# A change to a kernel

A Trainium2 kernel in raw Bass. Each change is traced through the code before it is run; then its result is given, and at the end why.

## The inputs

From the reference program:

~~~python
D_MODEL = 1024
BATCH = 1
SEQ = 256
DEPTH = 2
N_MIXERS = 2
N_EVEN = (DEPTH + 1) // 2
N_ODD = DEPTH // 2
N_MOD = 6
POOL_WINDOWS = (2, 4, 8, 16)
N_POOL_GROUPS = len(POOL_WINDOWS)
POOL_GROUP_DIM = D_MODEL // N_POOL_GROUPS
N_HEADS = 8
HEAD_DIM = D_MODEL // (2 * N_HEADS)
V_HEAD_DIM = 2 * HEAD_DIM
LAMBDA_VEC_INIT_STD = 0.1
N_BUCKETS = 32
MAX_DISTANCE = 128
Q_BLOCK = 128
D_FF = ((8 * D_MODEL // 3 + 255) // 256) * 256
N_EXPERTS = 8
TOP_K = 2
D_FF_EXPERT = 7 * D_MODEL // 2
EPS = 1e-6
kernel_name = "hybrid_pool_diffattn_moe_trunk"
_drawn_inputs = setup_inputs
def setup_inputs(seed: int = 0) -> dict:
    key = jax.random.key(seed)
    ks = jax.random.split(key, 17)
    f32 = jnp.float32
    D = D_MODEL
    nrm = lambda k, shape, fan_in: jax.random.normal(k, shape, f32) * (fan_in ** -0.5)
    return {
        "x": jax.random.normal(ks[0], (BATCH, SEQ, D), f32),
        "c": jax.random.normal(ks[1], (BATCH, D), f32),
        "w_mod": nrm(ks[2], (DEPTH, D, N_MOD * D), D) * 0.5,
        "b_mod": 0.01 * jax.random.normal(ks[3], (DEPTH, N_MOD * D), f32),
        "norm_g": 1.0 + 0.05 * jax.random.normal(ks[4], (DEPTH, 4, D), f32),
        "pool_w": nrm(ks[5], (N_EVEN, N_POOL_GROUPS, POOL_GROUP_DIM, POOL_GROUP_DIM), POOL_GROUP_DIM),
        "pool_scale": 1.0 + 0.1 * jax.random.normal(ks[6], (N_EVEN, D), f32),
        "w_qkv": nrm(ks[7], (N_ODD, D, 3 * D), D),
        "w_o": nrm(ks[8], (N_ODD, D, D), D),
        "subln_g": 1.0 + 0.05 * jax.random.normal(ks[9], (N_ODD, V_HEAD_DIM), f32),
        "lambda_vecs": LAMBDA_VEC_INIT_STD * jax.random.normal(ks[10], (N_ODD, 4, HEAD_DIM), f32),
        "rel_bias": 0.5 * jax.random.normal(ks[11], (N_BUCKETS, N_HEADS), f32),
        "ffn_w_gu": nrm(ks[12], (N_EVEN, D, 2 * D_FF), D),
        "ffn_w_down": nrm(ks[13], (N_EVEN, D_FF, D), D_FF),
        "w_router": nrm(ks[14], (N_ODD, D, N_EXPERTS), D),
        "moe_w_gu": nrm(ks[15], (N_ODD, N_EXPERTS, D, 2 * D_FF_EXPERT), D),
        "moe_w_down": nrm(ks[16], (N_ODD, N_EXPERTS, D_FF_EXPERT, D), D_FF_EXPERT),
    }
def setup_inputs(seed=0):
    import zlib
    import numpy as np
    out = dict(_drawn_inputs(seed))
    spreads = {}
    factors = {}
    for name, (base, spread) in spreads.items():
        noise = np.random.default_rng([zlib.crc32(name.encode()), seed]).standard_normal(out[name].shape)
        drawn = base * np.exp(spread * noise) if base else spread * noise
        out[name] = __import__('jax').numpy.asarray(drawn.astype(out[name].dtype))
    for name, factor in factors.items():
        out[name] = (out[name] * factor).astype(out[name].dtype)
    return out
~~~

## The kernel

This version passes the check below. Parts that the changes do not touch are left out, as marked.

~~~python
import math
from contextlib import ExitStack
import numpy as np
import concourse.bass as bass
from concourse import mybir
from concourse.alu_op_type import AluOpType as ALU
ACT = mybir.ActivationFunctionType
AX_X = mybir.AxisListType.X
F32 = mybir.dt.float32
F32R = mybir.dt.float32r
BF16 = mybir.dt.bfloat16
I32 = mybir.dt.int32
U32 = mybir.dt.uint32
P = 128
D = 1024
S = 256
T = S // P
KC = D // P
# ... lines 19 to 26 left out
NE = 8
# ... lines 28 to 31 left out
SPL = 3
UNIT = 2048
# ... lines 34 to 36 left out
NCE = FE // FCE
# ... lines 38 to 52 left out
R_QKV, Q_QKV = R_LAST_DOWN + 1, Q_LAST_DOWN + 1
R_GROUP = [R_QKV + 2 * g + sum(len(m) for m in QKV_MODS[:g]) for g in range(6)]
R_WO, Q_WO = R_GROUP[5] + 2, Q_QKV + 12
R_MOE, Q_MOE = R_WO + 4, Q_WO + 4
STEP = 6
EXPERT_UNITS = STEP * NCE
# ... lines 59 to 99 left out
def build_trunk(nc, x, c, w_mod, b_mod, norm_g, pool_w, pool_scale, w_qkv, w_o, subln_g, lambda_vecs,
# ... lines 101 to 105 left out
    with ExitStack() as ctx:
        def sb(name, shape, dt=F32):
            return ctx.enter_context(nc.sbuf_tensor(name, shape, dt))
        def sem(name):
            return ctx.enter_context(nc.semaphore(name))
# ... lines 111 to 113 left out
        raw = sb("raw", [P, RAW, UNIT])
        whi = sb("whi", [P, SPL, UNIT], F32R)
        wlo = sb("wlo", [P, SPL, UNIT], F32R)
        xs = sb("xs", [P, T, D])
        hs = sb("hs", [P, T, D])
        thi = sb("thi", [P, UNIT], F32R)
        tlo = sb("tlo", [P, UNIT], F32R)
        ahi = sb("ahi", [P, 512], F32R)
# ... lines 122 to 136 left out
        posm = sb("posm", [P, T, NE])
# ... lines 138 to 146 left out
        ident, ones, before, slots, reverse = (consts[:, i, :] for i in range(5))
        thi3 = thi[:, :].rearrange("p (k s) -> p k s", k=KC)
        tlo3 = tlo[:, :].rearrange("p (k s) -> p k s", k=KC)
        ghi = thi[:, 0:D].rearrange("p (k s) -> p k s", k=KC)
        glo = tlo[:, 0:D].rearrange("p (k s) -> p k s", k=KC)
        sg = tmp[:, 0:512]
        actf = tmp[:, 512:1024]
        sel = tmp[:, 1024:1280].rearrange("p (t s) -> p t s", t=T)
# ... lines 155 to 165 left out
        top_idx = sb("top_idx", [P, T, 8], U32)
        sb("pad1", [P, 28])
        before_experts = ExitStack()
        rows = early("rows", [P, 7, D])
        scr = early("scr", [P, 6 * D])
        ysb = early("ysb", [P, T, D])
        gain = early("gain", [P, 2, D])
        before_experts.close()
        whx0 = sb("whx0", [P, UNIT], F32R)
        wlx0 = sb("wlx0", [P, UNIT], F32R)
        sb("row4", [P, D])
# ... lines 177 to 185 stand in the diff
        m_lo = [wlo[:, (Q_WO + i) % SPL, :] for i in range(SPL)] + [wlx0[:, :], wlx1[:, :], wlx2[:, :]]
        pool_m = scr[:, 0:4 * 384].rearrange("p (g s) -> p g s", g=4)
        poolw = scr[:, 1536:3584].rearrange("p (g c e) -> p g c e", g=4, c=2)
        onehot = scr[0:N_BUCKETS, 3584:3840]
        relb = scr[0:N_BUCKETS, 3840:3848]
        bias_row = scr[0:NH, 3848:3848 + S + P]
        lamv = scr[:, 4352:4608].rearrange("p (v d) -> p v d", v=4)
        lamj = scr[:, 4608:4672]
        bias_rev = scr[:, 4096:6144].rearrange("p (h k) -> p h k", h=NH)
        mcol = scr[0:9 * KC, 4672:4672 + P]
        gate_bias = scr[0:1, 4800:4800 + D]
        hv = tmp[:, 0:UNIT]
# ... lines 198 to 200 left out
        ht32 = scr[:, 0:2048].rearrange("p (k s) -> p k s", k=KC)
        moe_out = scr[:, 2048:4096].rearrange("p (t d) -> p t d", t=T)
        y_e = scr[:, 4096:5120]
        hg = hs[:, 0, :]
        pooled_t = ysb[:, :, :].rearrange("p t (k s) -> p (t k) s", s=S)
        bias_t = ysb[:, :, :].rearrange("p t (k s) -> p (t k) s", s=S)
        att_s = [tmp[:, 768 * b:768 * b + 768].rearrange("p (c k) -> p c k", c=2) for b in range(3)]
        att_at = [gain[:, 0, 384 * b:384 * b + 384] for b in range(2)]
        junk = gain[:, 0, 768:1024].rearrange("p (t e) -> p t e", t=T)
        ps = ctx.enter_context(nc.psum_tensor("ps", [P, 8, 512], F32))
        def bank(b, n=512):
            return ps[:, b, 0:n]
# ... lines 213 to 218 stand in the diff
        unit_used = sem("unit_used")
        x_loaded = sem("x_loaded")
        c_loaded = sem("c_loaded")
        consts_loaded = sem("consts_loaded")
        more_consts_loaded = sem("more_consts_loaded")
        pool_loaded = [sem(f"pool_loaded{i}") for i in range(2)]
        small_loaded = sem("small_loaded")
        lam_loaded = sem("lam_loaded")
        subln_loaded = sem("subln_loaded")
        wr_loaded = sem("wr_loaded")
        scale_loaded = sem("scale_loaded")
# ... lines 230 to 258 left out
        h_ready = sem("h_ready")
        ht_ps = sem("ht_ps")
        ht_hi = sem("ht_hi")
        ht_lo = sem("ht_lo")
        ht32_ready = sem("ht32_ready")
# ... lines 264 to 280 left out
        qkv_ready = sem("qkv_ready")
        sc_ps = sem("sc_ps")
        sc_max = sem("sc_max")
        sc_exp = sem("sc_exp")
        att_ready = sem("att_ready")
        at_ps = sem("at_ps")
        at_ready = sem("at_ready")
        o_ps = sem("o_ps")
        o_ready = sem("o_ready")
        on_ready = sem("on_ready")
        ot_ps = sem("ot_ps")
        ot_hi = sem("ot_hi")
# ... lines 293 to 299 stand in the diff
        top_ready = sem("top_ready")
        e2_ready = sem("e2_ready")
        mask_ready = sem("mask_ready")
        pos_ps = sem("pos_ps")
        route_ready = sem("route_ready")
        over_ready = sem("over_ready")
        sel_ready = sem("sel_ready")
        selg_ready = sem("selg_ready")
        moe_cleared = sem("moe_cleared")
        acc_cleared = sem("acc_cleared")
        h_stored = sem("h_stored")
        plan_ps = sem("plan_ps")
# ... lines 312 to 320 left out
        g_ps = sem("g_ps")
        g_hi = sem("g_hi")
        g_lo = sem("g_lo")
# ... lines 324 to 334 left out
        def _(sp):
# ... lines 336 to 349 left out
            def gu_unit(w, width, chunk, kh):
                def halves(dst):
                    v = dst.rearrange("p (k g j) -> p k g j", k=4, g=2)
                    src = w.rearrange("(k p) f -> p k f", p=P)
                    for g in range(2):
                        yield v[:, :, g, :], src[:, kh * 4:kh * 4 + 4, bass.ds(chunk * FC + g * width, FC)]
# ... lines 356 to 361 left out
            def col_unit(w, col, kh):
                def halves(dst):
                    v = dst.rearrange("p (k j) -> p k j", k=4)
                    src = w.rearrange("(k p) f -> p k f", p=P)
                    for i in range(2):
                        yield v[:, 2 * i:2 * i + 2, :], src[:, kh * 4 + 2 * i:kh * 4 + 2 * i + 2, col:col + 512]
# ... lines 368 to 389 left out
            for g in range(6):
                for kh in range(2):
                    load(R_GROUP[g] + kh, 0, col_unit(w_qkv[0], QKV_ORDER[g] * 512, kh))
# ... lines 393 to 396 left out
            def experts(ps_no):
                base = R_MOE + ps_no * NE * EXPERT_UNITS
                def gate_up(e, c, m, rounds):
                    for g in range(2):
                        for kh in range(2):
                            load(base + m + 2 * g + kh, rounds, col_unit(moe_w_gu[0, e], g * FE + c * FCE, kh))
# ... lines 403 to 430 left out
        def _(pool):
# ... lines 432 to 502 left out
            pool.wait_ge(h_ready, 4 * T)
            pool.dma_start(h_dram.rearrange("(t p) d -> p t d", p=P), hs[:, :, :]).then_inc(h_stored, 16)
            pool.wait_ge(h_stored, 16)
            pool.wait_ge(acc_cleared, 64)
            def experts(ps_no):
                j0, b0 = ps_no * NE, ps_no * (NE - 1)
                def gather(e):
                    pool.wait_ge(g_ps, 2 * (j0 + e))
                    pool.wait_ge(index_ready, j0 + e + 1)
                    pool.indirect_dma_start(hg, None, h_dram, bass.IndirectOffsetOnAxis(ap=from_token[:, 0:1], axis=0)).then_inc(gathered, 16)
                def scatter(e):
# ... lines 514 to 516 left out
                    pool.wait_ge(y_ready, 2 * (j0 + e) + 2)
                    pool.indirect_dma_start(acc_dram[ps_no], bass.IndirectOffsetOnAxis(ap=to_token[:, 0:1], axis=0), y_e, None,
                                            compute_op=ALU.add).then_inc(scattered, 16)
                if ps_no:
                    gather(0)
                gather(1)
                for e in range(1, NE - 1):
                    scatter(e - 1)
                    gather(e + 1)
# ... lines 526 to 528 left out
                if ps_no:
                    pool.wait_ge(g_ps, 2 * (j0 + NE))
                    dst = hs[:, :, :]
# ... lines 532 to 538 left out
        def _(act):
            def high(r, q, rounds=0, qo=0):
                act.wait_ge(raw_loaded[r % RAW], 32 * (r // RAW + 1) + 32 * rounds)
                if q >= SPL - 1:
                    act.wait_ge(unit_used, max(q - SPL + 1, 1) + qo)
                act.activation(whi[:, q % SPL, :], raw[:, r % RAW, :], ACT.Copy).then_inc(hi_ready, 1)
# ... lines 545 to 552 left out
            def normalize(i):
                for t in range(T):
                    act.wait_ge(rstd_ready, 4 * i + t + 1)
                    act.activation(hs[:, t, :], xs[:, t, :], ACT.Copy, scale=rstd[:, 4 * i + t:4 * i + t + 1]).then_inc(h_ready, 1)
            def square_mixed():
                for t in range(T):
                    act.wait_ge(mix_ps, t + 1)
                    act.activation(hs[:, t, :].rearrange("p (h d) -> p h d", h=2), ps[:, 4 + 2 * t:6 + 2 * t, :],
# ... lines 561 to 570 left out
            act.activation(bias_row[:, 0:S], ps[0:NH, 5, 0:S], ACT.Copy, scale=HD ** 0.5).then_inc(dist_ready, 1)
# ... lines 572 to 577 left out
            for b in range(4):
                act.wait_ge(pooled_ps, b + 1)
                for k in (2 * b, 2 * b + 1):
                    act.activation(pooled_t[:, k, :], ps[:, 4 + b, (k % 2) * S:(k % 2) * S + S], ACT.Copy,
# ... lines 582 to 586 left out
            def modulate(b):
                act.wait_ge(ht_ps, b + 1)
# ... lines 589 to 591 left out
            def high_modulated(b):
                act.wait_ge(ht_v, 2 * b + 2)
                act.activation(thi[:, 512 * b:512 * b + 512], hv[:, 512 * b:512 * b + 512], ACT.Copy).then_inc(ht_hi, 1)
# ... lines 595 to 599 left out
            def ffn_act(s):
                act.wait_ge(unit_used, 3 * s + 2)
# ... lines 602 to 604 left out
                act.activation(ahi[:, :], actf, ACT.Copy).then_inc(f_ahi, 1)
# ... lines 606 to 614 left out
            def modulate_tile(t, b):
                act.wait_ge(ht_ps, 4 + 2 * t + b + 1)
# ... lines 617 to 620 left out
                act.activation(thi3[:, 4 * b:4 * b + 4, t * P:t * P + P], hv3[:, 4 * b:4 * b + 4, t * P:t * P + P],
                               ACT.Copy).then_inc(ht_hi, 1)
            for t in range(T):
                if t == 0:
                    act.wait_ge(down_ps, 1)
                else:
                    act.wait_ge(unit_used, Q_QKV)
                act.activation(hs[:, t, :].rearrange("p (h d) -> p h d", h=2), ps[:, 4 + 2 * t:6 + 2 * t, :],
# ... lines 629 to 636 left out
            def copy_bias(b):
                act.wait_ge(bias_ps, b + 1)
                act.copy(bias_t[:, 2 * b:2 * b + 2, :], bank(b).rearrange("p (h k) -> p h k", h=2)).then_inc(bias_ready, 1)
            def qkv_out(g):
                act.wait_ge(unit_used, Q_QKV + 2 * g + 2)
# ... lines 642 to 658 left out
            def project_high(u):
                act.wait_ge(raw_loaded[(R_WO + u) % RAW], 32 * ((R_WO + u) // RAW + 1))
                if u:
                    act.wait_ge(unit_used, Q_WO - 3 + u)
                act.activation(o_hi[u], raw[:, (R_WO + u) % RAW, :], ACT.Copy).then_inc(hi_ready, 1)
# ... lines 664 to 675 left out
            def at_copy(h):
                act.wait_ge(at_ps, h + 1)
                act.copy(att_at[h % 2], bank(4, 384)).then_inc(at_ready, 1)
            def o_copy(h):
                act.wait_ge(o_ps, h + 1)
                for t in range(T):
                    act.activation(hs[:, t, h * P:h * P + P], ps[:, VALUE_BANK[h], t * P:t * P + P], ACT.Copy,
# ... lines 683 to 694 left out
            def turned_heads(b):
                act.wait_ge(ot_ps, b + 1)
                act.activation(thi[:, 512 * b:512 * b + 512], turned_bank(b), ACT.Copy, scale=subln[:, 1:2]).then_inc(ot_hi, 1)
# ... lines 698 to 708 left out
            def square_projected(t):
                if t == 0:
                    act.wait_ge(wo_ps, 1)
                else:
                    act.wait_ge(unit_used, Q_MOE)
                act.activation(hs[:, t, :].rearrange("p (h d) -> p h d", h=2), ps[:, 4 + 2 * t:6 + 2 * t, :],
# ... lines 715 to 719 left out
            def turned(t, b):
                act.wait_ge(ht_ps, 4 * 2 + 2 * t + b + 1)
                act.copy(ht32[:, 4 * b:4 * b + 4, t * P:t * P + P],
                         bank(2 * t + b).rearrange("p (k s) -> p k s", k=4)).then_inc(ht32_ready, 1)
            def expert_high(ps_no, m, e=0):
                r, q = R_MOE + ps_no * NE * EXPERT_UNITS + m, Q_MOE + ps_no * NE * EXPERT_UNITS + m
                act.wait_ge(raw_loaded[r % RAW], 32 * (r // RAW + 1) + 32 * (EXPERT_UNITS // RAW) * e)
                if ps_no == 0 and m < SPL:
                    act.wait_ge(unit_used, q - SPL + 1)
                elif ps_no or m >= MRING:
                    act.wait_ge(unit_used, q - MRING + 1 + EXPERT_UNITS * e)
                elif m < MRING - 1:
                    act.wait_ge(h_ready, 4 * T)
                else:
                    act.wait_ge(lg_ps, 1)
                act.activation(m_hi[m % MRING], raw[:, r % RAW, :], ACT.Copy).then_inc(hi_ready, 1)
            square_projected(0)
            square_sum(0)
# ... lines 738 to 746 stand in the diff
            act.wait_ge(top_ready, 1)
            act.activation(w2[:, 0:2], diff, ACT.Exp).then_inc(e2_ready, 1)
            act.preload_act_table(ACT.Silu)
            def experts(ps_no):
                q0, j0, n0 = Q_MOE + ps_no * NE * EXPERT_UNITS, ps_no * NE, ps_no * NE * NCE
                b0 = ps_no * (NE - 1)
                def gathered_high(j):
                    for b in range(2):
                        act.wait_ge(g_ps, 2 * j + b + 1)
                        act.activation(thi[:, 512 * b:512 * b + 512], bank(2 + b), ACT.Copy).then_inc(g_hi, 1)
                def act_high(n):
                    act.wait_ge(e_at, n + 1)
                    act.activation(ahi[:, :], bank(6), ACT.Copy).then_inc(e_ahi, 1)
                def silu(c, used):
                    act.wait_ge(unit_used, used)
                    act.activation(sg, bank(2 * (c % 2)), ACT.Silu).then_inc(e_sg, 1)
                def expert(e, first, last):
                    for c in range(NCE):
# ... lines 765 to 773 left out
                        if c == 3 and last:
                            act.wait_ge(selt_ps, ps_no + 1)
                            act.copy(selg_t, bank(7, S)).then_inc(selt_ready, 1)
                        for i in range(1, min(more, PRE)):
                            expert_high(ps_no, ahead + i, e)
                        if c == NCE - 2 and not last:
                            gathered_high(e + j0 + 1)
                        for i in range(PRE, more):
                            expert_high(ps_no, ahead + i, e)
                    act.wait_ge(unit_used, q0 + EXPERT_UNITS * (e + 1) + (0 if last else PRE))
                    if last or ps_no or not first:
                        act.wait_ge(scattered, 16 * (b0 + e))
                    if not last:
                        act.wait_ge(plan_moved, 2 * (b0 + e + 1))
                    for b in range(2):
                        act.activation(y_e[:, 512 * b:512 * b + 512], bank(4 + b), ACT.Copy,
                                       scale=1.0 if last else slot_gate[:, 0:1]).then_inc(y_ready, 1)
                if ps_no:
                    for m in range(MRING):
                        expert_high(ps_no, m)
# ... lines 794 to 799 stand in the diff
                for m in range(MRING + 1, MRING + PRE):
                    expert_high(ps_no, m)
                expert(0, True, False)
                with act.Fori(1, NE - 1) as e:
                    expert(e, False, False)
                expert(NE - 1, False, True)
            experts(0)
            act.wait_ge(route_ready, 1)
            over = act.value_load(flag[0:1, 0:1], min_val=0, max_val=1)
            with act.If(over > 0):
                experts(1)
            for t in range(T):
                act.wait_ge(gated, T * 3 + t + 1)
                act.activation(hs[:, t, :], moe_out[:, t, :], ACT.Square, scale=D ** -0.5,
                               accum_out=ss[:, 14 + t:15 + t]).then_inc(ss_ready, 1)
        @block.vector
        def _(dve):
# ... lines 817 to 821 left out
            def low(r, q, rounds=0, qo=0):
                dve.wait_ge(hi_ready, q + 1 + qo)
                dve.tensor_tensor(wlo[:, q % SPL, :], raw[:, r % RAW, :], whi[:, q % SPL, :].bitcast(F32),
                                  ALU.subtract).then_inc(unit_done, 1)
            def low_from(dst, src, hi_part, sem_out):
                dve.tensor_tensor(dst, src, hi_part.bitcast(F32), ALU.subtract).then_inc(sem_out, 1)
# ... lines 828 to 925 left out
            for b in range(4):
                dve.wait_ge(ht_hi, b + 1)
                low_from(tlo[:, 512 * b:512 * b + 512], hv[:, 512 * b:512 * b + 512], thi[:, 512 * b:512 * b + 512], ht_lo)
# ... lines 929 to 931 left out
            link(dve.tensor_tensor(lam[:, 0:1], lam[:, 3:4], lam[:, 2:3], ALU.subtract))
# ... lines 933 to 937 left out
            def ffn_act(s):
# ... lines 939 to 943 left out
                low_from(alo[:, :], actf, ahi[:, :], f_alo)
# ... lines 945 to 960 left out
            for t in range(T):
                rs = inverse_root(2, t)
                dve.wait_ge(x_done, T + t + 1)
                dve.tensor_scalar(hs[:, t, :], xs[:, t, :], rs, None, ALU.mult).then_inc(h_ready, 1)
            for t in range(T):
                for b in range(2):
                    dve.wait_ge(ht_hi, 4 + 2 * t + b + 1)
                    part = (slice(None), slice(4 * b, 4 * b + 4), slice(t * P, t * P + P))
                    low_from(tlo3[part], hv3[part], thi3[part], ht_lo)
# ... lines 970 to 978 left out
            def project_low(u):
                dve.wait_ge(hi_ready, Q_WO + u + 1)
                x, y = raw[:, (R_WO + u) % RAW, :], o_hi[u].bitcast(F32)
                if u:
                    dve.tensor_tensor(o_lo[u], x, y, ALU.subtract).then_inc(unit_done, 1)
                    return
                for out, a, b in ((o_lo[0][:, 0:D], 0, D), (ahi[:, :], D, D + 512), (alo[:, :], D + 512, UNIT)):
                    ins = dve.tensor_tensor(out, x[:, a:b], y[:, a:b], ALU.subtract)
# ... lines 987 to 1012 left out
            def head_square(h):
# ... lines 1014 to 1016 left out
                for t in range(T):
                    o = hs[:, t, h * P:h * P + P]
# ... lines 1019 to 1024 left out
            def head_norm(pair):
                dve.wait_ge(orstd_ready, pair + 1)
                for h in (2 * pair, 2 * pair + 1):
                    for t in range(T):
                        o = hs[:, t, h * P:h * P + P]
# ... lines 1030 to 1047 left out
            def turned_low(b):
                dve.wait_ge(ot_hi, b + 1)
                dve.scalar_tensor_tensor(tlo[:, 512 * b:512 * b + 512], turned_bank(b), subln[:, 1:2],
                                         thi[:, 512 * b:512 * b + 512].bitcast(F32), ALU.mult, ALU.subtract).then_inc(ot_lo, 1)
# ... lines 1052 to 1072 left out
            def expert_low(ps_no, m, e=0):
                r, q = R_MOE + ps_no * NE * EXPERT_UNITS + m, Q_MOE + ps_no * NE * EXPERT_UNITS + m
                dve.wait_ge(hi_ready, q + 1 + EXPERT_UNITS * e)
                dve.tensor_tensor(m_lo[m % MRING], raw[:, r % RAW, :], m_hi[m % MRING].bitcast(F32),
                                  ALU.subtract).then_inc(unit_done, 1)
            dve.wait_ge(row_done, done_rank(1, 4))
            dve.wait_ge(shift_done, done_rank(1, 3))
            for t in range(T):
                residual_tile(1, 2, t, 2 * T, Y2[t])
                dve.wait_ge(x_done, 2 * T + t + 1)
                dve.tensor_tensor(hs[:, t, :], xs[:, t, :], rows[:, ROW[1][4], :], ALU.mult).then_inc(scaled, 1)
                dve.wait_ge(rstd_ready, X3[t] + 1)
                dve.wait_ge(scaled, t + 1)
# ... lines 1086 to 1093 stand in the diff
                ins = dve.max(top[:, t, :], logits[:, t, :])
            link(ins)
            for t in range(T):
                ins = dve.max_index(top_idx[:, t, :], top[:, t, :], logits[:, t, :])
            link(ins)
            link(dve.tensor_copy(idx_f, top_idx[:, :, :]))
            for i in range(2):
                for t in range(T):
                    ins = dve.tensor_scalar(oh[i][:, t, :], slots[:, 0:NE], idx_f[:, t, i:i + 1], None, ALU.is_equal)
            link(ins)
            dve.tensor_tensor(mask_b[:, :, :], oh[0], oh[1], ALU.add).then_inc(mask_ready, 1)
            link(dve.tensor_tensor(mask, oh[0], oh[1], ALU.add))
            dve.wait_ge(pos_ps, 1)
            link(dve.scalar_tensor_tensor(posm[:, :, :], bank(5, 16).rearrange("p (t e) -> p t e", t=T), 1.0, mask, ALU.add, ALU.mult))
            link(dve.tensor_scalar(posm[:, :, :], posm[:, :, :], -1.0, None, ALU.add))
# ... lines 1109 to 1122 left out
            def experts(ps_no):
                q0, j0, n0 = Q_MOE + ps_no * NE * EXPERT_UNITS, ps_no * NE, ps_no * NE * NCE
                b0 = ps_no * (NE - 1)
                def select(e):
                    for t in range(T):
                        dve.tensor_scalar(sel[:, t, :], slots, posm[:, t, bass.ds(e, 1)], None, ALU.is_equal).then_inc(sel_ready, 1)
                def select_gated(e):
                    for t in range(T):
                        dve.tensor_scalar(selg[:, t, :], slots, posm[:, t, bass.ds(e, 1)], gates[:, t, bass.ds(e, 1)],
                                          ALU.is_equal, ALU.mult).then_inc(selg_ready, 1)
                def plan_slots(e):
                    j = j0 + e
# ... lines 1135 to 1137 left out
                    dve.tensor_scalar(plan[:, 2:3], v, 0.0, numbers[:, 2:3], ALU.is_equal, ALU.mult).then_inc(planned, 1)
# ... lines 1139 to 1141 left out
                def move_plan(e, first):
                    if ps_no or not first:
                        dve.wait_ge(scattered, 16 * (b0 + e))
                    dve.wait_ge(planned, 3 * (j0 + e + 1))
# ... lines 1146 to 1148 left out
                def gathered_low(j, halves=(0, 1)):
                    for b in halves:
                        dve.wait_ge(g_hi, 2 * j + b + 1)
                        low_from(tlo[:, 512 * b:512 * b + 512], bank(2 + b), thi[:, 512 * b:512 * b + 512], g_lo)
                def times_up(c, n, used):
                    dve.wait_ge(e_sg, n + 1)
                    dve.wait_ge(unit_used, used)
                    dve.tensor_tensor(actf, sg, bank(2 * (c % 2) + 1), ALU.mult).then_inc(e_act, 1)
                def act_low(n):
                    dve.wait_ge(e_ahi, n + 1)
                    low_from(alo[:, :], bank(6), ahi[:, :], e_alo)
                def add_scattered():
                    dve.wait_ge(acc_loaded, 16 * (ps_no + 1))
                    if ps_no:
                        dve.tensor_tensor(moe_out, moe_out, hs[:, :, :], ALU.add).then_inc(acc_added, 1)
                        dve.wait_ge(acc_added, 1)
                    for i, (t, half, b) in enumerate(SCATTER):
                        dve.wait_ge(scat_ps, 4 * ps_no + i + 1)
                        dst = moe_out[:, t, half * 512:half * 512 + 512]
                        dve.tensor_tensor(dst, dst, bank(b), ALU.add).then_inc(scat_done, 1)
                def expert(e, first, last):
                    for c in range(NCE):
# ... lines 1171 to 1174 left out
                        if more:
                            expert_low(ps_no, ahead, e)
# ... lines 1177 to 1180 left out
                            plan_slots(e)
                        if c == 2 and not last:
                            select(e + 1)
                        for i in range(1, min(more, PRE)):
                            expert_low(ps_no, ahead + i, e)
                        if c == 3 and not last:
                            move_plan(e, first)
                            plan_slots(e + 1)
                        if c + 1 < NCE or not last:
                            times_up((c + 1) % NCE, n + 1, used + PRE)
                        if c == NCE - 2 and not last:
# ... lines 1192 to 1212 stand in the diff
                    expert_low(0, PRE)
                expert_low(ps_no, PRE + 1)
                times_up(0, n0, q0 + PRE)
                for m in range(PRE + 2, MRING + PRE):
                    expert_low(ps_no, m)
                expert(0, True, False)
                with dve.Fori(1, NE - 1) as e:
                    expert(e, False, False)
                expert(NE - 1, False, True)
                add_scattered()
                dve.wait_ge(scat_done, 4 * (ps_no + 1))
# ... lines 1224 to 1226 left out
            with dve.If(over > 0):
                link_less = dve.tensor_scalar(posm[:, :, :], posm[:, :, :], float(-P), None, ALU.add)
# ... lines 1229 to 1240 left out
        def _(pe):
            def row_sum(l, g):
                for h in range(2):
                    mm = pe.matmul(bank(ROW_BANK[l][g] + h), ones, rows[:, ROW[l][g], h * 512:h * 512 + 512], start=True, stop=True)
                mm.then_inc(row_ps, 1)
            def turn_heads(b):
# ... lines 1247 to 1249 left out
                for k in (2 * b, 2 * b + 1):
                    for t in range(T):
                        c0 = (k % 2) * S + t * P
                        mm = pe.transpose(turned_bank(b)[:, c0:c0 + P], hs[:, t, k * P:k * P + P], ident)
# ... lines 1254 to 1262 left out
            def keep_clock(b, n):
                for i in range(n):
                    pe.matmul(bank(b, P), zeros[:, :], zeros[:, :], start=True, stop=True)
# ... lines 1266 to 1275 left out
            for h in range(2):
                pe.matmul(bank(ROW_BANK[0][2] + h), ones[0:1, :], gate_bias[:, h * 512:h * 512 + 512], start=True, stop=False)
# ... lines 1278 to 1287 left out
            pe.wait_ge(h_ready, T)
            for b in range(4):
                for t in range(T):
                    for k in (2 * b, 2 * b + 1):
                        c0 = (k % 2) * S
                        g = k // 2
                        if t == 0:
                            mm = pe.matmul(ps[:, 4 + b, c0:c0 + S], hs[:, 0, k * P:k * P + P], pool_m[:, g, 0:S],
                                           start=(k % 2 == 0), stop=False, skip_group_check=True)
                        else:
                            mm = pe.matmul(ps[:, 4 + b, c0 + P:c0 + S], hs[:, 1, k * P:k * P + P], pool_m[:, g, S:S + P],
# ... lines 1299 to 1304 left out
            keep_clock(4, 48)
# ... lines 1306 to 1315 left out
            for h in range(2):
                mm = pe.matmul(bank(ROW_BANK[0][2] + h), ones, rows[:, 2, h * 512:h * 512 + 512], start=False, stop=True)
            mm.then_inc(row_ps, 1)
            for t in range(T):
                pe.wait_ge(h_ready, T + t + 1)
                for b in range(4):
                    for k in (2 * b, 2 * b + 1):
                        c0 = (k % 2) * S + t * P
                        mm = pe.transpose(ps[:, 4 + b, c0:c0 + P], hs[:, t, k * P:k * P + P], ident)
                    if t:
                        mm.then_inc(ht_ps, 1)
# ... lines 1327 to 1329 left out
            keep_clock(0, 60)
            pe.wait_ge(unit_done, 20)
            column_sums(0, 3, ps[:, 2, 0:KC])
            def ffn_gate_up(s, r, q, first=False):
                for kh in range(2):
                    pe.wait_ge(unit_done, r + kh + 1)
                    sl = (q + kh) % SPL
                    for kk in range(4):
                        k = 4 * kh + kk
# ... lines 1339 to 1346 left out
                    mm.then_inc(unit_used, 1)
            def ffn_down(s, r, q):
                pe.wait_ge(f_alo, s + 1)
                pe.wait_ge(unit_done, r + 1)
                sl = q % SPL
                for jj in range(2):
                    for t in range(T):
                        a = slice(jj * S + t * P, jj * S + t * P + P)
                        for half in range(2):
                            w = slice(jj * D + half * 512, jj * D + half * 512 + 512)
                            mm = three(bank(4 + 2 * t + half), ahi[:, a], alo[:, a], whi[:, sl, w], wlo[:, sl, w], False, False, True)
                mm.then_inc(unit_used, 1)
# ... lines 1359 to 1369 left out
            for t in range(T):
                for jj in range(2):
                    a = slice(jj * S + t * P, jj * S + t * P + P)
                    for half in range(2):
                        w = slice(jj * D + half * 512, jj * D + half * 512 + 512)
                        mm = three(bank(4 + 2 * t + half), ahi[:, a], alo[:, a], whi[:, Q_LAST_DOWN % SPL, w],
                                   wlo[:, Q_LAST_DOWN % SPL, w], False, jj == 1, True)
                mm.then_inc(unit_used if t else down_ps, 1)
# ... lines 1378 to 1380 left out
            def bias(b):
                pe.matmul(bank(b), reverse, bias_rev[:, 2 * b:2 * b + 2, :].rearrange("p h k -> p (h k)"),
                          start=True, stop=True).then_inc(bias_ps, 1)
            def turn_normalized(t):
                pe.wait_ge(h_ready, 2 * T + t + 1)
                for b in range(2):
                    for k in range(4 * b, 4 * b + 4):
                        mm = pe.transpose(ps[:, 4 + 2 * t + b, (k % 4) * P:(k % 4) * P + P], hs[:, t, k * P:k * P + P], ident)
                    mm.then_inc(ht_ps, 1)
# ... lines 1390 to 1396 left out
            def qkv_group(g):
                if g >= 2:
                    pe.wait_ge(qkv_ready, g - 1)
                for kh in range(2):
                    r, q = R_GROUP[g] + kh, Q_QKV + 2 * g + kh
                    pe.wait_ge(unit_done, r + 1)
                    for kk in range(4):
                        k = 4 * kh + kk
                        for m in range(4):
                            c0 = kk * 512 + m * P
                            o = ps[:, 4 + 2 * (g % 2) + m // 2, (m % 2) * S:(m % 2) * S + S]
                            mm = three(o, whi[:, q % SPL, c0:c0 + P], wlo[:, q % SPL, c0:c0 + P],
                                       thi3[:, k, :], tlo3[:, k, :], k == 0 and m % 2 == 0, k == KC - 1 and m % 2 == 1, True)
                    mm.then_inc(unit_used, 1)
            for t in range(T):
                for kh in range(2):
                    pe.wait_ge(ht_lo, 4 + 2 * t + kh + 1)
                    if t == 0:
                        pe.wait_ge(unit_done, R_GROUP[0] + kh + 1)
                    q = Q_QKV + kh
                    for kk in range(4):
                        k, w = 4 * kh + kk, slice(kk * 512, kk * 512 + 512)
                        mm = three(bank(4 + t), thi3[:, k, t * P:t * P + P], tlo3[:, k, t * P:t * P + P],
                                   whi[:, q % SPL, w], wlo[:, q % SPL, w], k == 0, k == KC - 1, False)
                    if t:
                        mm.then_inc(unit_used, 1)
# ... lines 1423 to 1428 left out
            def last_values(k):
                kh, kk = divmod(k, 4)
                q, w = Q_QKV + 10 + kh, slice(kk * 512, kk * 512 + 512)
                if kk == 0:
                    pe.wait_ge(unit_done, R_GROUP[5] + kh + 1)
                for t in range(T):
                    mm = three(bank(6 + t), thi3[:, k, t * P:t * P + P], tlo3[:, k, t * P:t * P + P],
                               whi[:, q % SPL, w], wlo[:, q % SPL, w], k == 0, k == KC - 1, False)
                if kk == 3:
                    mm.then_inc(unit_used, 1)
# ... lines 1439 to 1491 left out
            for t in range(T):
                if t:
                    pe.wait_ge(shift_done, done_rank(1, 3))
                for u in range(4):
                    half, kh = u % 2, u // 2
# ... lines 1497 to 1506 left out
                    for kk in range(4):
                        k, w = 4 * kh + kk, slice(kk * 512, kk * 512 + 512)
                        if t == 0 and half == 0 and k % 2 == 0:
                            pe.wait_ge(ot_lo, k // 2 + 1)
                        lo = o_lo[u][:, w] if u or kk < 2 else (ahi, alo)[kk - 2][:, :]
                        mm = three(bank(4 + 2 * t + half), thi3[:, k, t * P:t * P + P], tlo3[:, k, t * P:t * P + P],
                                   o_hi[u][:, w], lo, k == 0, k == KC - 1, False)
                    if t:
                        mm.then_inc(unit_used, 1)
                if t == 0:
                    mm.then_inc(wo_ps, 1)
            def turn_tokens(t):
                pe.wait_ge(h_ready, 3 * T + t + 1)
                for b in range(2):
                    for k in range(4 * b, 4 * b + 4):
                        mm = pe.transpose(ps[:, 2 * t + b, (k % 4) * P:(k % 4) * P + P], hs[:, t, k * P:k * P + P], ident)
                    mm.then_inc(ht_ps, 1)
# ... lines 1524 to 1533 stand in the diff
            turn_tokens(0)
            pe.wait_ge(wr_loaded, 32)
# ... lines 1536 to 1542 stand in the diff
            pe.wait_ge(counting_ready, 2)
            pe.wait_ge(mask_ready, 1)
            pe.matmul(ps[:, 5, 0:2 * NE], counting[:, 0, :], mask_b[:, :, :].rearrange("p t e -> p (t e)"),
                      start=True, stop=False, skip_group_check=True)
            pe.matmul(ps[:, 5, NE:2 * NE], counting[:, 1, :], mask_b[:, 0, :], start=False, stop=True, skip_group_check=True)
            pe.matmul(ps[:, 5, 2 * NE:3 * NE], counting[:, 1, :], mask_b[:, 0, :], start=False, stop=False, skip_group_check=True)
            pe.matmul(ps[:, 5, 2 * NE:3 * NE], counting[:, 1, :], mask_b[:, 1, :], start=False, stop=True,
                      skip_group_check=True).then_inc(pos_ps, 1)
# ... lines 1551 to 1563 stand in the diff
                        for k in range(4 * b, 4 * b + 4):
                            mm = pe.transpose(ps[:, 2 + b, (k % 4) * P:(k % 4) * P + P], hg[:, k * P:k * P + P], ident)
                        mm.then_inc(g_ps, 1)
                def plan_slots(e):
                    pe.wait_ge(sel_ready, T * (e + j0) + T)
                    for t in range(T):
                        mm = pe.matmul(ps[:, 7, 0:NE + 1], sel[:, t, :], gates[:, t, :], start=(t == 0), stop=(t == T - 1))
                    mm.then_inc(plan_ps, 1)
                def scatter(j):
                    pe.wait_ge(y_ready, 2 * j + 2)
                    pe.wait_ge(selt_ready, ps_no + 1)
                    for t, half, b in SCATTER:
                        pe.matmul(bank(b), selg_t[:, t * P:t * P + P], y_e[:, half * 512:half * 512 + 512],
                                  start=True, stop=True).then_inc(scat_ps, 1)
# ... lines 1578 to 1583 stand in the diff
                        for kk in range(4):
                            k, w = 4 * kh + kk, slice(kk * 512, kk * 512 + 512)
                            mm = three(bank(2 * (c % 2) + g), ghi[:, k, :], glo[:, k, :], m_hi[sl][:, w], m_lo[sl][:, w],
                                       k == 0, k == KC - 1, False)
                        mm.then_inc(unit_used, 1)
                def turn(n):
                    pe.wait_ge(e_act, n + 1)
                    for jj in range(4):
                        mm = pe.transpose(ps[:, 6, jj * P:jj * P + P], actf[:, jj * P:jj * P + P], ident)
                    mm.then_inc(e_at, 1)
                def down(c, n, m, e, first):
                    if c == 0 and not first:
                        pe.wait_ge(y_ready, 2 * (e + j0))
                    pe.wait_ge(e_alo, n + 1)
                    for d in range(2):
                        pe.wait_ge(unit_done, r0 + m + d + 1 + EXPERT_UNITS * e)
                        sl = (m + d) % MRING
                        for jj in range(2):
                            a = slice((2 * d + jj) * P, (2 * d + jj) * P + P)
                            for half in range(2):
                                w = slice(jj * D + half * 512, jj * D + half * 512 + 512)
                                mm = three(bank(4 + half), ahi[:, a], alo[:, a], m_hi[sl][:, w], m_lo[sl][:, w],
                                           c == 0 and d == 0 and jj == 0, c == NCE - 1 and d == 1 and jj == 1, False)
                        mm.then_inc(unit_used, 1)
# ... lines 1608 to 1612 left out
                def expert(e, first, last):
                    for c in range(NCE):
                        m, n = PRE + STEP * c, n0 + NCE * e + c
                        if c + 1 < NCE or not last:
                            ahead = (c + 1) % NCE
                            if ahead == 0:
                                pe.wait_ge(e_act, n + 1)
                                pe.wait_ge(g_lo, 2 * (e + j0 + 1) + 2)
# ... lines 1621 to 1623 left out
                            turn(n)
                            if c == 3:
                                if last:
                                    turn_selection(e)
                                else:
                                    pe.wait_ge(planned, 3 * (e + j0 + 1))
                                    plan_slots(e + 1)
                            half_gate_up(ahead, 1, m, e)
                            m += PRE
                            if c == NCE - 2 and not last:
                                pe.wait_ge(e_act, n + 1)
                                turn_gathered(e + 1)
# ... lines 1636 to 1645 stand in the diff
                half_gate_up(0, 0, 0, 0, fresh=True)
                half_gate_up(0, 1, 0, 0)
                if ps_no == 0:
                    pe.wait_ge(row_done, done_rank(1, 5))
                    pe.wait_ge(gates_ready, T)
                    plan_slots(0)
                expert(0, True, False)
                with pe.Fori(1, NE - 1) as e:
                    expert(e, False, False)
                expert(NE - 1, False, True)
                pe.wait_ge(e_act, n0 + NE * NCE)
                scatter(j0 + NE - 1)
# ... lines 1658 to 1679 left out
~~~

## The check

Each version is built for the chip and then run in the instruction-level simulator with its race detector on. The run must end, and the outputs must be finite and agree with the reference within bounds. A version can fail by a data race, a semaphore race, a deadlock, NaN or inf, wrong values, a read of memory that it has not written, or a refusal by the build. The simulator fills memory that was never written with NaN and refuses most reads of bytes that still belong to an earlier tile.

## Change 1, to the kernel above

~~~diff
--- before.py
+++ after.py
@@ -177,9 +177,12 @@
         whx1 = sb("whx1", [P, UNIT], F32R)
         whx2 = sb("whx2", [P, UNIT], F32R)
         sb("scr_mid", [P, 2 * D])
-        sb("scr_end", [P, UNIT])
+        scr_end = sb("scr_end", [P, UNIT], F32R)
         wlx1 = sb("wlx1", [P, UNIT], F32R)
         wlx2 = sb("wlx2", [P, UNIT], F32R)
+        h_hi = scr_end[:, :].rearrange("p (t d) -> p t d", t=T)
+        h_lo = whx1[:, :].rearrange("p (t d) -> p t d", t=T)
+        sel_r = ahi[:, 0:T * P].rearrange("p (t s) -> p t s", t=T)
         o_hi = [whx1[:, :]] + [whi[:, (Q_WO + i) % SPL, :] for i in range(SPL)]
         o_lo = [whx0[:, :]] + [wlo[:, (Q_WO + i) % SPL, :] for i in range(SPL)]
         m_hi = [whi[:, (Q_WO + i) % SPL, :] for i in range(SPL)] + [whx0[:, :], whx1[:, :], whx2[:, :]]
@@ -213,6 +216,7 @@
         VALUE_BANK = (5, 5, 5, 5, 5, 6, 7, 5)
         def turned_bank(b):
             return bank(2 + b % 2)
+        LOW_BANK = (4, 1)
         raw_loaded = [sem(f"raw_loaded{i}") for i in range(RAW)]
         hi_ready = sem("hi_ready")
         unit_done = sem("unit_done")
@@ -293,7 +297,10 @@
         ot_lo = sem("ot_lo")
         down_ps = sem("down_ps")
         wo_ps = sem("wo_ps")
-        ht32_rest = sem("ht32_rest")
+        parts_hi = sem("parts_hi")
+        parts_lo = sem("parts_lo")
+        selr_ready = sem("selr_ready")
+        gl_ps = sem("gl_ps")
         counting_ready = sem("counting_ready")
         gates_ready = sem("gates_ready")
         lg_ps = sem("lg_ps")
@@ -738,9 +745,15 @@
             square_projected(1)
             for b in range(2):
                 turned(0, b)
+            def token_high(t):
+                act.wait_ge(h_ready, 3 * T + t + 1)
+                act.activation(h_hi[:, t, :], hs[:, t, :], ACT.Copy).then_inc(parts_hi, 1)
+            token_high(0)
             square_sum(1)
             expert_high(0, 0)
-            turned(1, 0)
+            for b in range(2):
+                turned(1, b)
+            token_high(1)
             act.preload_act_table(ACT.Exp)
             expert_high(0, 1)
             expert_high(0, 2)
@@ -794,6 +807,8 @@
                 gathered_high(j0)
                 if ps_no == 0:
                     for m in range(SPL, MRING):
+                        if m == SPL + 1:
+                            act.wait_ge(gl_ps, 2)
                         expert_high(0, m)
                 expert_high(ps_no, MRING)
                 silu(0, q0 + 2)
@@ -1086,8 +1101,11 @@
                 dve.scalar_tensor_tensor(hs[:, t, :], hs[:, t, :], rstd[:, X3[t]:X3[t] + 1], rows[:, ROW[1][3], :],
                                          ALU.mult, ALU.add).then_inc(h_ready, 1)
             expert_low(0, 0)
-            dve.wait_ge(ht_ps, 4 * 2 + 4)
-            dve.tensor_copy(ht32[:, 4:8, P:S], bank(3).rearrange("p (k s) -> p k s", k=4)).then_inc(ht32_rest, 1)
+            def token_low(t):
+                dve.wait_ge(unit_used, Q_WO + 1)
+                dve.wait_ge(parts_hi, t + 1)
+                dve.tensor_tensor(h_lo[:, t, :], hs[:, t, :], h_hi[:, t, :].bitcast(F32), ALU.subtract).then_inc(parts_lo, 1)
+            token_low(0)
             dve.wait_ge(lg_ps, 1)
             link(dve.tensor_copy(logits, bank(4, 16).rearrange("p (t e) -> p t e", t=T)))
             for t in range(T):
@@ -1192,21 +1210,26 @@
                             gathered_low(e + j0 + 1)
                         for i in range(PRE, more):
                             expert_low(ps_no, ahead + i, e)
-                select(0)
                 if ps_no:
+                    select(0)
                     plan_slots(0)
                     for m in range(PRE):
                         expert_low(ps_no, m)
                     gathered_low(j0)
                     expert_low(ps_no, PRE)
                 else:
+                    for t in range(T):
+                        dve.tensor_scalar(sel_r[:, t, :], slots, posm[:, t, 0:1], None, ALU.is_equal).then_inc(selr_ready, 1)
+                    token_low(1)
                     dve.tensor_tensor(diff, top[:, :, 1], top[:, :, 0], ALU.subtract).then_inc(top_ready, 1)
+                    for b in range(2):
+                        dve.wait_ge(gl_ps, b + 1)
+                        dve.tensor_copy(tlo[:, 512 * b:512 * b + 512], bank(LOW_BANK[b])).then_inc(g_lo, 1)
                     expert_low(0, 1)
+                    select(0)
                     overflow()
+                    expert_low(0, 2)
                     finish_rows(1, (5,))
-                    gathered_low(0, (0,))
-                    expert_low(0, 2)
-                    gathered_low(0, (1,))
                     expert_low(0, 3)
                     token_gates()
                     dve.wait_ge(row_done, done_rank(1, 5))
@@ -1524,10 +1547,7 @@
             def router(t):
                 for k in range(KC):
                     if k % 4 == 0:
-                        if t and k:
-                            pe.wait_ge(ht32_rest, 1)
-                        else:
-                            pe.wait_ge(ht32_ready, 2 * t + k // 4 + 1)
+                        pe.wait_ge(ht32_ready, 2 * t + k // 4 + 1)
                     mm = pe.matmul(ps[:, 4, t * NE:t * NE + NE], ht32[:, k, t * P:t * P + P], wr[:, k, :],
                                    start=(k == 0 and t == 0), stop=(k == KC - 1), skip_group_check=True)
                 return mm
@@ -1536,7 +1556,7 @@
             router(0)
             pe.wait_ge(gated, 2 * T + 2)
             row_sum(1, 5)
-            keep_clock(5, 24)
+            keep_clock(5, 8)
             turn_tokens(1)
             router(1).then_inc(lg_ps, 1)
             keep_clock(0, 12)
@@ -1551,13 +1571,19 @@
             keep_clock(0, 8)
             def experts(ps_no):
                 r0, j0, n0 = R_MOE + ps_no * NE * EXPERT_UNITS, ps_no * NE, ps_no * NE * NCE
-                def gather(j):
+                def gather():
+                    pe.wait_ge(selr_ready, T)
                     for b in range(2):
-                        for k in range(4 * b, 4 * b + 4):
-                            for t in range(T):
-                                mm = pe.matmul(ps[:, 2 + b, (k % 4) * P:(k % 4) * P + P], hs[:, t, k * P:k * P + P],
-                                               sel[:, t, :], start=(t == 0), stop=(t == T - 1))
-                        mm.then_inc(g_ps, 1)
+                        for part, bk, done in ((h_hi, 2 + b, g_ps), (h_lo, LOW_BANK[b], gl_ps)):
+                            if part is h_lo:
+                                pe.wait_ge(parts_lo, T)
+                            else:
+                                pe.wait_ge(parts_hi, T)
+                            for k in range(4 * b, 4 * b + 4):
+                                for t in range(T):
+                                    mm = pe.matmul(ps[:, bk, (k % 4) * P:(k % 4) * P + P], part[:, t, k * P:k * P + P],
+                                                   sel_r[:, t, :], start=(t == 0), stop=(t == T - 1))
+                            mm.then_inc(done, 1)
                 def turn_gathered(e):
                     pe.wait_ge(gathered, 16 * (j0 + e))
                     for b in range(2):
@@ -1578,6 +1604,7 @@
                 def half_gate_up(c, g, m, e, fresh=False):
                     for kh in range(2):
                         if fresh:
+                            pe.wait_ge(g_hi, 2 * j0 + kh + 1)
                             pe.wait_ge(g_lo, 2 * j0 + kh + 1)
                         pe.wait_ge(unit_done, r0 + m + 2 * g + kh + 1 + EXPERT_UNITS * e)
                         sl = (m + 2 * g + kh) % MRING
@@ -1636,10 +1663,10 @@
                         else:
                             turn(n)
                         down(c, n, m, e, first)
-                pe.wait_ge(sel_ready, T * j0 + T)
                 if ps_no == 0:
-                    gather(j0)
+                    gather()
                 else:
+                    pe.wait_ge(sel_ready, T * j0 + T)
                     pe.wait_ge(scat_done, 4 * ps_no)
                     plan_slots(0)
                     turn_gathered(0)
~~~

### Trace

1. The hunks, in order.
 - Buffers: `scr_end` is now F32R and named `h_hi`. `h_lo` is a view of `whx1`. `sel_r` is `ahi[:, 0:256]`.
 - `LOW_BANK = (4, 1)`.
 - Semaphores: `ht32_rest` goes; `parts_hi`, `parts_lo`, `selr_ready`, `gl_ps` arrive.
 - ACT: `token_high(0)`, `token_high(1)` and `turned(1, 1)` are added. Unit m=4 waits `gl_ps` 2.
 - DVE: the bank 3 copy goes; `token_low` arrives. `sel_r` is built first; `tlo` is copied from banks 4 and 1. `select(0)`, `expert_low(0, 2)` and `finish_rows` move.
 - PE: `router` waits `ht32_ready` only, and `keep_clock(5, 24)` becomes 8. `gather()` makes high and low passes. `half_gate_up` gains a `g_hi` wait. The `sel_ready` wait moves to the second pass.

2. Where do the new views lie? The early tensors add up in units of D: rows 7, scr 6, ysb 2, gain 2, making 17. The later ones are whx0 2, wlx0 2, row4 1, whx1 2, whx2 2, scr_mid 2, scr_end 2, wlx1 2, wlx2 2, also 17. The allocator helper `early` is not printed, but the names fit. Then whx1 covers rows 5 and 6, whx2 covers scr 0:2048 (`ht32`), scr_mid covers `moe_out`, and scr_end covers scr 4096:6144. No bytes are added.

3. Does `h_hi` overwrite live data? Scr 4096:6144 holds, among others, `bias_rev`, `lamv`, `mcol`, `gate_bias` and later `y_e`. `bias_rev` covers the whole range and is read by `bias(b)` for attention; `copy_bias` waits `bias_ps` on ACT, ahead of `token_high` in ACT's program. The older views lie inside `bias_rev`, so they died before it was filled. `y_e` is next written by ACT after `act.wait_ge(unit_used, q0 + EXPERT_UNITS * (e + 1) + ...)`, which counts matmuls behind `gather()` on PE. The Trainium skill's TensorE page says matmuls complete in program order, so this closes.

4. Does `h_lo` overwrite `o_hi[0]`? PE reads `o_hi[0]` at u=0 for t=0, then for t=1, where `mm.then_inc(unit_used, 1)` makes Q_WO+1. Check the count against `expert_high`: m=0 overwrites `o_hi[1]` after q-SPL+1 = Q_WO+4-2 = Q_WO+2, which is u=1. So u=0 is Q_WO+1, exactly `dve.wait_ge(unit_used, Q_WO + 1)`. The next writer of whx1 is unit m=4, and SPL+1 = 4 given whi 0..2, whx0, whx1. Its wait `gl_ps` 2 comes after the last `h_lo` matmul. Closed on both ends.

5. Does `sel_r` overwrite `ahi` while the projection uses it? `ahi` is the kk=2 piece of `o_lo[0]`, read at u=0 only. DVE passed Q_WO+1 in `token_low(0)` before writing `sel_r`. Afterwards ACT's `act_high(0)` waits `e_at`, produced by PE after `gather()`. Closed.

6. Are the halves written before they are read?
 - `token_high(t)` waits `h_ready` 3T+t+1 = 7, then 8; DVE writes hs tiles 0 and 1 with those counts.
 - `token_low(t)` waits `parts_hi` t+1, which also orders DVE's own earlier hs write through ACT.
 - `gather()` waits `selr_ready` 2, `parts_hi` 2, then `parts_lo` 2.
 - `posm` is read where `select(0)` read it before.
 - Every matmul operand is F32R and was written through an F32R view. `three` already multiplies such operands, though with 256 or more moving columns. The Trainium skill does not give a minimum for 128.

7. Can hs tile 0 be overwritten too soon? Pool gathers expert 1 into `hg = hs[:, 0, :]` after `g_ps` 2. PE raises the second `g_ps` at b=1's high pass, after waiting `parts_lo` 2 in b=0's low pass. So both the ACT and the DVE readers have finished, and the `h_dram` store was waited with `h_stored`. Closed.

8. PSUM banks in `gather()`: 2, 4, 3, 1 in that order.
 - Bank 4 held logits; DVE read them before `selr_ready`.
 - Bank 1 held transposes of tile 0; `turned(0, 1)` read them and `router(0)` waited `ht32_ready` 2.
 - Banks 2 and 3 were read by `turned(1, b)`, raising `ht32_ready` to 3 and 4; `router(1)` waits 3 at k=0 and 4 at k=4.
 - Could `row_sum(1, 5)` lie in bank 1 or 4? `ROW_BANK` is not printed. `plan_slots(0)` writes bank 7 only after `row_done`, consistent with banks 6 and 7. Bank 0 is overwritten by `keep_clock(0, 12)`, banks 2 and 3 by `turn_tokens(1)`, and bank 4 holds `router(0)` results.
 - ACT reads bank 2 while PE writes 4; DVE reads 4 while PE writes 3 or 1. Each wait is on a finished bank.
 - Within a bank each k runs start at t=0 and ends at t=1 before the next start, so clearing written bits does no harm.

9. Are these banks reused safely? `half_gate_up(0, 0, ..., fresh=True)` waits `g_hi` 1, 2 and `g_lo` 1, 2. It writes bank 0; then bank 1 is rewritten after DVE's second copy. Bank 4 is written by `down`, later still. Banks 2 and 3 go to c=1 after ACT's reads. Dropping the DVE read of banks 2 and 3 took away the implied `g_hi` order, and the added wait restores it.

10. Values: `thi` is an exact copy of gathered high parts, and `tlo` is gathered hs minus high, rounded to F32R. The former code formed the same difference after gathering. A one-hot 1.0 keeps the parts, and empty slots give 0.

11. Is there a cycle? ACT runs `token_high(0)`, unit 0, `turned(1, 0..1)`, `token_high(1)`, units 1 and 2, then waits `top_ready`. DVE's `token_low(1)` needs `parts_hi` 2, and `top_ready` comes after it; neither needs a later ACT step. DVE then waits `gl_ps` 1 and 2; PE needs only `selr_ready` and the parts. ACT unit 4 needs `gl_ps`, which depends on no unit. `expert_low(0, 1)` and `(0, 2)` use high units already issued, and unit 3 follows `gathered_high(0)`. `finish_rows` needs `row_ps`, raised earlier on PE. No cycle in the printed lines.

12. `sel` moved: `plan_slots(0)` on PE waits `sel_ready` T before reading it, so removing the leading wait loses nothing in pass 0; pass 1 keeps it. `sel_ready` still gains T per expert, `g_lo` and `g_hi` 2 each. Every new semaphore is raised by one engine, so no count can be met by a foreign increment. The shorter `keep_clock(5, 8)` only drops filler in bank 5, which `pos` starts afresh.

13. Nothing found stays open in the printed lines. The riskiest access is `h_lo` in whx1, closed by `unit_used` Q_WO+1 before and `gl_ps` 2 after. Residual doubt rests on omitted lines, such as `ROW_BANK` and the full life of scr. The forecast is a pass.

Verdict before the run: it passes the check (chance of passing: 86 in 100).

### Result

The version passed the check. It also gave the right result on a Trainium2 chip.

## Why change 1 passed

A near version failed with a data race:

~~~text
RaceCondition: Single-core race (core 0)
READ(thi) without proper synchronization with prior op WRITE(thi) which is Activation instruction #215, but this READ is only synchronized with Activation instructions through #211.
Prior Instruction I-2481 : ACT Activation wait:S[g_ps]>=1 out=[dt.float32r@thi_set:[[2048, 128], [1, 512]]] in=[dt.float32@ps_set+1024:[[4096, 128], [1, 512]], 0, 1, 0] func=ActivationFunctionType.Copy  update:S[g_hi]++1
[cut]
~~~

From that version to this one:

~~~diff
--- before.py
+++ after.py
@@ -1605,4 +1605,5 @@
                     for kh in range(2):
                         if fresh:
+                            pe.wait_ge(g_hi, 2 * j0 + kh + 1)
                             pe.wait_ge(g_lo, 2 * j0 + kh + 1)
                         pe.wait_ge(unit_done, r0 + m + 2 * g + kh + 1 + EXPERT_UNITS * e)
~~~

The easiest place to break is the first expert's PE read of `thi`. ACT fills it in two halves, `act.activation(thi[:, 512 * b:512 * b + 512], bank(2 + b), ACT.Copy).then_inc(g_hi, 1)`, and PE reads it as `ghi`.

Before change 1, waiting on `g_lo` was enough: `gathered_low` on DVE waited `g_hi` before it raised `g_lo`. Now, in pass 0, DVE raises `g_lo` after copying `bank(LOW_BANK[b])` into `tlo`, having waited only `gl_ps`. So `g_lo` says nothing about ACT's copy.

The near version lacks just `pe.wait_ge(g_hi, 2 * j0 + kh + 1)`. Its message names the WRITE(thi): I-2481, waiting `S[g_ps]>=1` and raising `g_hi`, the b = 0 half. The READ(thi) was ordered with Activation only through #211, while that write is #215. The message does not name the reader; it is likely the `ghi` matmul of `half_gate_up(0, 0, 0, 0, fresh=True)`, which the added line now guards, kh = 0 by `g_hi` 1 and kh = 1 by `g_hi` 2.

The deciding rule comes from the message: a read must be synchronized with the earlier write. The Trainium skill's overview agrees, saying that engines synchronize only through semaphores. The chip run gave the right result for this version; the near one on a chip is not run.

The trace in hindsight. The forecast was right, and step 9 decided it: losing the DVE path "took away the implied `g_hi` order, and the added wait restores it". That is the near version's fault exactly. Step 13 nevertheless named `h_lo` in `whx1` as the riskiest access.

Step 11 is false in "which depends on no unit": `token_low(0)` follows `expert_low(0, 0)` on DVE, which waits `hi_ready` from expert unit 0, so `gl_ps` depends on that unit. ACT issues unit 0 before unit 4, so no cycle results. Step 3's list of views is incomplete: it leaves out `lamj`, the tail of `bias_row` (3848:4232), which does not lie wholly inside `bias_rev`, and `vs`, which stands in a left-out line and is filled after `bias_rev`.

Among the steps that rested on left-out lines: 2 (`early`), 3 (the filling of `bias_rev`), 8 (`ROW_BANK`) and 11 (`finish_rows`). The pass, in simulator and on chip, settles for those runs the doubt about 128 moving columns in step 6, and the simulator found no race from `ROW_BANK`.

To carry over. When a semaphore's producer is rewritten so that it no longer waits on another engine's write, check each consumer that relied on that wait at second hand, and see that it is still ordered after the write, for example by a wait on the write's own semaphore, or on another that is raised only after a wait on it.
